# A change to a kernel

A Trainium2 kernel in raw Bass. Each change is traced through the code before it is run; then its result is given, and at the end why.

## The inputs

From the reference program:

~~~python
D_MODEL = 1024
BATCH = 1
SEQ = 128
DEPTH = 2
DEC_BATCH = 1
DEC_SEQ = 512
PAST_LEN = 128
GRID_W = 64
Q_BLOCK = 128
EPS = 1e-6
ROPE_THETA = 10000.0
N_MLA = (DEPTH + 1) // 2
N_GQA = DEPTH // 2
MLA_HEADS = 16
MLA_NOPE = 64
MLA_ROPE = 32
MLA_V = 64
Q_LORA = 384
KV_LORA = 256
KV_DIM = KV_LORA + MLA_ROPE
MLA_SCALE = 1.0 / math.sqrt(MLA_NOPE + MLA_ROPE)
GQA_HEADS = 16
GQA_KV_HEADS = 4
GQA_GROUP = GQA_HEADS // GQA_KV_HEADS
GQA_HEAD_DIM = 64
GQA_SCALE = 1.0 / math.sqrt(GQA_HEAD_DIM)
N_GROUPS = 4
EXPERTS_PER_GROUP = 4
N_EXPERTS = N_GROUPS * EXPERTS_PER_GROUP
TOP_K = 2
EXPERT_FF = 256
kernel_name = "hybrid_mla_gqa_hmoe_diffusion_step"
_drawn_inputs = setup_inputs
def setup_inputs(seed: int = 0) -> dict:
    key = jax.random.key(seed)
    ks = iter(jax.random.split(key, 40))
    f32 = jnp.float32
    D = D_MODEL
    def nrm(shape, scale):
        return scale * jax.random.normal(next(ks), shape, f32)
    def gain(shape):
        return 1.0 + 0.05 * jax.random.normal(next(ks), shape, f32)
    return {
        "x_prompt": nrm((BATCH, SEQ, D), 1.0),
        "x_sample": nrm((DEC_BATCH, DEC_SEQ, D), 1.0),
        "cache_mla": nrm((DEC_BATCH, N_MLA, PAST_LEN, KV_DIM), 1.0),
        "cache_gqa": nrm((DEC_BATCH, N_GQA, PAST_LEN, 2, GQA_KV_HEADS, GQA_HEAD_DIM), 1.0),
        "c": nrm((DEC_BATCH, D), 1.0),
        "c_ctx": nrm((D,), 1.0),
        "ada_w": nrm((DEPTH, D, 6 * D), 0.5 * D ** -0.5),
        "ada_b": nrm((DEPTH, 6 * D), 0.01),
        "norm_mix": gain((DEPTH, D)),
        "norm_ffn": gain((DEPTH, D)),
        "mla_w_dq": nrm((N_MLA, D, Q_LORA), D ** -0.5),
        "mla_q_norm": gain((N_MLA, Q_LORA)),
        "mla_w_uq": nrm((N_MLA, Q_LORA, MLA_HEADS * (MLA_NOPE + MLA_ROPE)), Q_LORA ** -0.5),
        "mla_w_dkv": nrm((N_MLA, D, KV_DIM), D ** -0.5),
        "mla_kv_norm": gain((N_MLA, KV_LORA)),
        "mla_w_uk": nrm((N_MLA, KV_LORA, MLA_HEADS, MLA_NOPE), KV_LORA ** -0.5),
        "mla_w_uv": nrm((N_MLA, KV_LORA, MLA_HEADS, MLA_V), KV_LORA ** -0.5),
        "mla_w_o": nrm((N_MLA, MLA_HEADS * MLA_V, D), (MLA_HEADS * MLA_V) ** -0.5),
        "gqa_w_qkv": nrm((N_GQA, D, (GQA_HEADS + 2 * GQA_KV_HEADS) * GQA_HEAD_DIM), D ** -0.5),
        "gqa_q_norm": gain((N_GQA, GQA_HEAD_DIM)),
        "gqa_k_norm": gain((N_GQA, GQA_HEAD_DIM)),
        "gqa_w_o": nrm((N_GQA, GQA_HEADS * GQA_HEAD_DIM, D), (GQA_HEADS * GQA_HEAD_DIM) ** -0.5),
        "moe_w_group": nrm((DEPTH, D, N_GROUPS), D ** -0.5),
        "moe_b_group": nrm((DEPTH, N_GROUPS), 0.01),
        "moe_w_expert": nrm((DEPTH, D, N_EXPERTS), D ** -0.5),
        "moe_b_expert": nrm((DEPTH, N_EXPERTS), 0.01),
        "moe_w_gate": nrm((DEPTH, N_EXPERTS, D, EXPERT_FF), D ** -0.5),
        "moe_w_up": nrm((DEPTH, N_EXPERTS, D, EXPERT_FF), D ** -0.5),
        "moe_w_down": nrm((DEPTH, N_EXPERTS, EXPERT_FF, D), EXPERT_FF ** -0.5),
        "final_norm": gain((D,)),
    }
def setup_inputs(seed=0):
    import zlib
    import numpy as np
    out = dict(_drawn_inputs(seed))
    spreads = {}
    factors = {'cache_mla': 4.451,
     'cache_gqa': 5.08,
     'ada_b': 3.662,
     'mla_q_norm': 8.0,
     'gqa_q_norm': 8.0,
     'moe_b_group': 5.744,
     'moe_b_expert': 8.0}
    for name, (base, spread) in spreads.items():
        noise = np.random.default_rng([zlib.crc32(name.encode()), seed]).standard_normal(out[name].shape)
        drawn = base * np.exp(spread * noise) if base else spread * noise
        out[name] = __import__('jax').numpy.asarray(drawn.astype(out[name].dtype))
    for name, factor in factors.items():
        out[name] = (out[name] * factor).astype(out[name].dtype)
    return out
~~~

## The kernel

This version passes the check below. Parts that the changes do not touch are left out, as marked.

~~~python
from contextlib import ExitStack
import numpy as np
import concourse.bass as bass
from concourse import mybir
F32 = mybir.dt.float32
I32 = mybir.dt.int32
ALU = mybir.AluOpType
ACT = mybir.ActivationFunctionType
AX = mybir.AxisListType
ds = bass.ds
P = 128
D = 1024
KD = D // P
NTILE = 5
LAT = NTILE - 1
NKEYT = 6
KEYS = NKEYT * P
LKEYS = 5 * P
EPS = 1e-6
HEADS = 16
PAIR = HEADS // 2
NOPE, ROPE, VD = 64, 32, 64
# ... lines 23 to 31 left out
TOK = NTILE * P
# ... lines 33 to 40 left out
SLOT = 4096
NSLOT = 4
HALF_SLOT = SLOT // 2
PER_PAIR = 2 * NTILE
STEPS = PAIR * PER_PAIR
NB = LKEYS // P
QW = 2 * P
GROUPS = PAIR * NTILE
# ... lines 49 to 51 left out
MIXED_AT = ({STEPS - 1: ((0, 1),), STEPS + 1: ((1, 2),)}, {GROUPS + 1: ((0, 1),)})
# ... lines 53 to 55 left out
AW = 384
ADA_START = 6
UKV_BEFORE = 13
# ... lines 59 to 71 stand in the diff
COPIED = ((1, 2, 2, 2, 3, 5), (1, 2, 3, 5))
COPIES = 6
UQ_COLS = HEADS * QD
ADA_AT = (2, 9)
# ... lines 76 to 82 stand in the diff
ROUNDS = (SLOT_TILES - RING_N - 1) // RING_N
LOOPED = RING_N * ROUNDS
# ... lines 85 to 87 left out
C_ID, C_PS, C_EPS, C_ONE = 0, P, P + 2, P + 4
C_TRI, C_CM = C_ONE + P, C_ONE + 2 * P
# ... lines 90 to 109 left out
C_END = C_IO + FED * P
MODC = 4 * KD
STATS = {"mix0": 0, "ffn0": 1, "mix1": 2, "ffn1": 3, "end": 4}
VB_COND, VB_QN, VB_BIAS, VB_GAIN, VB_END = 0, 16, 19, 35, 43
# ... lines 114 to 119 left out
XB = 32
XQ = P // XB
# ... lines 122 to 130 left out
R_PL = R_BEF + NTILE * NE
# ... lines 132 to 134 left out
def program(nc, ctx, A, O):
    def sb(name, cols, dt=F32):
        return ctx.enter_context(nc.sbuf_tensor(name, [P, cols], dt))
# ... lines 138 to 140 left out
    def S(name, layer=None):
        key = name if layer is None else f"{name}_{layer}"
        if key not in sems:
            sems[key] = ctx.enter_context(nc.semaphore(key))
        return sems[key]
    const = sb("const", C_END)
    X = sb("X", NTILE * D)
    colb = sb("colb", VB_END)
    cond = sb("cond", 2 * KD)
    modc = sb("modc", 2 * MODC)
    modt = sb("modt", P)
    mod_vec = sb("mod_vec", 2 * P + 1)
    qkn_row = sb("qkn_row", 2 * HD)
    rbias, rw = sb("rbias", 2 * NR), sb("rw", KD * RWC)
    ssq_half = sb("ssq_half", 1)
    table_of = sb("table_of", 1)
    ssq, rstd, st = sb("ssq", NTILE), sb("rstd", NTILE), sb("st", NTILE)
    k_turn = sb("k_turn", 2 * ROPE)
# ... lines 159 to 164 stand in the diff
    ends, rounds = plan[:, 4 * SLOT_TILES:4 * SLOT_TILES + NE], plan[:, 4 * SLOT_TILES + NE:]
    ps = ctx.enter_context(nc.psum_tensor("ps", [P, 8 * BANK], F32))
    slots = nc.dram_tensor("slot_rows", (ROWS, D), F32).ap()
    modraw = [nc.dram_tensor(f"mod_raw{l}", (ADA_G, 2, 6 * D), F32).ap() for l in range(2)]
    modrow = [nc.dram_tensor(f"mod_rows{l}", (2, 6, D), F32).ap() for l in range(2)]
    eps = const[:, C_EPS:C_EPS + 1]
    ident, ones, tri = const[:, C_ID:C_ID + P], const[:, C_ONE:C_ONE + P], const[:, C_TRI:C_TRI + P]
    def bank(b, n=BANK, at=0):
        return ps[:, b * BANK + at:b * BANK + at + n]
    def ring(at, n):
        return arena[:, at:at + n]
    def ar(at, n):
        return arena[:, RING + at:RING + at + n]
    def xt(t):
        return X[:, t * D:(t + 1) * D]
    w_wo0, w_wo1, w_uq = ring(0, SLOT), ring(SLOT, SLOT), ring(SLOT, 3 * UQ_COLS)
# ... lines 181 to 209 left out
    W_PT = ((ar(18944, NB * QW), ar(18944 + NB * QW, NB * QW)), (ring(12288, NB * QW), ring(12288 + NB * QW, NB * QW)))
    W_PP = ring(12288 + 2 * NB * QW, 2 * P)
    G_P = (ar(17664, LKEYS), ar(17664 + LKEYS, LKEYS), ring(15104, LKEYS), ring(15104 + LKEYS, LKEYS))
    oT = (ar(21120, PAIR * TOK), ar(21504, PAIR * TOK))
    mod_raw = (ar(26624, AW), ar(26624 + AW, AW))
    modg, zeros = ar(27392, ADA_G * P), ar(25216, D)
    vecb = modg[:, 0:P]
    e_h, e_hT, e_junk, e_r, e_row = ar(0, NTILE * D), ar(6144, 2 * D), ar(8192, D), ar(9216, 1024), ar(11776, 4 * D)
    e_LT = ar(10816, P)
    e_first = [ar(5120 + t * FED * P, FED * P) if t < LAT else ar(10944, FED * P) for t in range(NTILE)]
    e_chunks = [ar(15872 + t * D, D) for t in range(CHUNKED)]
    gate_m, norm_row = ar(11776, 2 * D), ar(13824, D)
    e_sil, e_hid, e_hidT = (ar(6144 + k * RING_N * FF, RING_N * FF) for k in range(3))
    e_xs, e_xsT, e_y = (ar(15872 + k * RING_N * D, RING_N * D) for k in range(3))
    gu_slot = (ring(2 * SLOT, SLOT), ring(3 * SLOT, SLOT), ring(0, SLOT))
    dn_slot = (ring(SLOT, HALF_SLOT), ring(SLOT + HALF_SLOT, HALF_SLOT), ar(25088, HALF_SLOT))
# ... lines 226 to 231 stand in the diff
        return 2 * (t % 4)
    def step(s):
# ... lines 234 to 250 left out
        half, at = divmod(it - 1, 2)
# ... lines 252 to 265 left out
        at = (s % 2) * 2 * BANK
# ... lines 267 to 279 left out
        at = m * TOK + it * P
        return oT[l][:, at:at + n * P]
    def ada_bank(j):
        return bank(6 + j % 2 if j < ADA_0 else 7, ADA_ITEMS[j][2])
    def ada_slot_of(j):
        return ADA_SLOT[j] if j < ADA_0 else 2 - (j - ADA_0) % 2
    def ada_at(j):
        return ada_slot[ada_slot_of(j)][:, 0:KD * ADA_ITEMS[j][2]]
    def ada_landed(j):
        s = ada_slot_of(j)
        return S(f"ada_landed{s}"), 32 * sum(ada_slot_of(i) == s for i in range(j + 1))
# ... lines 291 to 297 stand in the diff
        return 32 * sum(j % 2 == b for j in range(ADA_START, n))
    def mix_bank(it):
# ... lines 300 to 324 left out
    def load_rows(eng, l, row, u):
        for q in range(XQ):
            dst = split(e_xs[q * XB:(q + 1) * XB, nth(u, D)], P // XB)
            src = slots[ds(row, P), q * (D // XQ):(q + 1) * (D // XQ)].rearrange("(r b) c -> b r c", b=XB)
            eng.dma_start(dst, src).then_inc(S(f"xs_landed{u % RING_N}", l), 16)
    def rounds_needed(eng, l):
        eng.wait_ge(S("routed"), l + 1)
        return eng.value_load(rounds[0:1, 0:1], min_val=1, max_val=ROUNDS)
    first_inputs = [(vecb[0:VB_END], A["vec_b"]), (const[:, 0:C_ONE], A["const"][:, 0:C_ONE])]
# ... lines 334 to 340 stand in the diff
        late_inputs.append((rbias[:, l * NR + NE:(l + 1) * NR], A["moe_b_group"][l:l + 1, :].broadcast_to([P, NG])))
        late_inputs.append((rbias[:, l * NR:l * NR + NE], A["moe_b_expert"][l:l + 1, :].broadcast_to([P, NE])))
    block = ctx.enter_context(nc.Block())
    @block.sync
    def _(sp):
        def load(sem, dst, src, kk):
            n = src.shape[1]
            half = (kk + 1) // 2 * (n // kk)
            sp.dma_start(dst[:, 0:half], src[:, 0:half]).then_inc(sem, 16)
            sp.dma_start(dst[:, half:n], src[:, half:n]).then_inc(sem, 16)
        def load_ada(j):
            if ada_freed(j):
                sp.wait_ge(S("ada_made"), ada_freed(j))
            src = A["ada_w"][ADA_OFF[j]:ADA_OFF[j + 1]].rearrange("(p n) -> p n", p=P)
            load(ada_landed(j)[0], ada_at(j), src, KD)
        def in_pieces(sem, dst, src):
            for a in range(0, dst.shape[1], PIECE):
                sp.dma_start(dst[:, a:a + PIECE], src[:, a:a + PIECE]).then_inc(sem, 16)
        def load_gu(l, e):
            in_pieces(landed(("gu", l, e)), slot_of(("gu", l, e)), A["moe_gu"][l, e])
        def load_dn(l, e):
            in_pieces(landed(("dn", l, e)), slot_of(("dn", l, e)), A["moe_w_down"][l, e])
        def end_of(e):
            return sp.value_load(ends[0:1, e:e + 1], min_val=1, max_val=SLOT_TILES)
        def mod_fetch(l, part):
            for b in range(2):
                sp.wait_ge(S(f"mod_raw_out{b}"), raw_stored(b, ADA_PART[l, part]))
# ... lines 368 to 374 stand in the diff
                             modraw[l][:, v, a * P:b * P].rearrange("g (k p) -> k g p", p=P)).then_inc(S("mod_landed"), 16)
                at = (2 * l + v) * 6 * KD
# ... lines 377 to 388 stand in the diff
                    sp.dma_start(e_row[:, at:at + D], modrow[l][v, c:c + 1, :].broadcast_to([P, D])).then_inc(S("rows_e"), 16)
            sp.dma_start(rw[:], A["moe_router"][l]).then_inc(S("router_landed"), 16)
        def experts(l):
            if l == 0:
                sp.wait_ge(S("pv_done"), PV0)
            load_gu(l, 0)
            if l:
                sp.wait_ge(S("qk_ready"), NTILE + 2)
                rows_e_in(1)
                sp.wait_ge(S("pv_done"), wide_done(PAIR - 1, HALF[1]))
            load_gu(l, 1)
            sp.wait_ge(S("mixed"), NTILE * (l + 1))
# ... lines 401 to 405 left out
            sp.wait_ge(S("xs_landed2", l), 16 * XQ)
            load_dn(l, 2)
            sp.wait_ge(S("routed"), l + 1)
            for e in range(NE - RING_N):
                end = end_of(e)
                sp.wait_ge(S("gu_done", l), end)
                load_gu(l, e + RING_N)
                if e:
                    end = end_of(e - 1)
                    sp.wait_ge(S("y_done", l), end)
                    load_dn(l, e + RING_N - 1)
            end = end_of(NE - RING_N - 1)
            sp.wait_ge(S("y_done", l), end)
            load_dn(l, NE - 1)
            for v in range(2):
                sp.dma_start(gate_m[:, v * D:(v + 1) * D], modrow[l][v, 5:6, :].broadcast_to([P, D])).then_inc(S("gates_m"), 16)
            if l == 0:
                sp.dma_start(g_V[:, 0:NK], A["cache_gqa"][0, 0, :, 1].rearrange("t h d -> t (h d)")).then_inc(S("cache_landed"), 16)
                sp.dma_start(g_cache, A["cache_gqa"][0, 0, :, 0].rearrange("t h d -> t (h d)")).then_inc(S("cache_landed"), 16)
        def load_x(t):
            sp.dma_start(xt(t), A["x_sample"][0, (t - 1) * P:t * P, :]).then_inc(S(f"x_landed{t}"), 16)
# ... lines 427 to 439 left out
        sp.wait_ge(S("ada_made"), 1 + max(j for j in range(ADA_0) if ada_slot_of(j) in (3, 4)))
        load(S("uq_landed"), w_uq, A["mla_w_uq"], 3)
        sp.dma_start(q_sin, A["q_sin"]).then_inc(S("uq_landed"), 16)
        for j in range(ADA_0, ADA_ALL):
# ... lines 444 to 446 left out
            if j == ADA_0 + 3:
                mod_store(0)
        sp.wait_ge(S("ada_made"), 1 + max(j for j in range(ADA_ALL) if ada_slot_of(j) == 2))
        load(S("wo_landed", 0), w_wo0, A["mla_w_o"][0], KD)
        sp.wait_ge(S("made"), made_by(PAIR))
        load(S("wo_landed", 0), w_wo1, A["mla_w_o"][1], KD)
        rows_e_in(0)
        sp.wait_ge(S("ada_made"), ADA_ALL)
        experts(0)
        for b in range(3):
            name = (f"qkv{b}", 1, 0)
            if b < 2:
                end = end_of(NE - RING_N + b)
                sp.wait_ge(S("gu_done", 0), end)
            if b:
# ... lines 462 to 467 stand in the diff
        experts(1)
        for t in range(NTILE):
            sp.wait_ge(S("y_ready"), t + 1)
            dst = O[0][0] if t == 0 else O[1][0, (t - 1) * P:t * P, :]
            sp.dma_start(dst, y_rows[:, t * D:(t + 1) * D]).then_inc(S("results_stored"), 16)
        sp.wait_ge(S("results_stored"), 16 * NTILE)
    @block.gpsimd
    def _(pool):
        pool.wait_ge(S("projected"), 1)
        for dst, src in late_inputs:
            pool.dma_start(dst, src).then_inc(S("late_inputs"), 16)
# ... lines 479 to 486 left out
        for l in range(2):
# ... lines 488 to 507 left out
            for n, (t, high) in enumerate(GATHERS):
# ... lines 509 to 512 left out
                rows, at = (e_low[t], e_high[t])[high], 2 * t + high
                pool.indirect_dma_start(rows, None, slots, bass.IndirectOffsetOnAxis(ap=slot_i[:, at:at + 1], axis=0))\
                    .then_inc(S(f"gathered{t}"), 16)
# ... lines 516 to 522 stand in the diff
        act.wait_ge(S("cols_ready"), 1)
        act.activation(cond[:], colb[:, VB_COND:VB_COND + 2 * KD], ACT.Silu).then_inc(S("cond_ready"), 1)
        def square(t, junk):
            act.activation(junk, xt(t), ACT.Square, accum_out=ssq[:, t:t + 1])
            act.drain()
            root(t)
        def root(t, bias=eps):
            act.activation(st[:, t:t + 1], ssq[:, t:t + 1], ACT.Sqrt, scale=1.0 / D, bias=bias).then_inc(S("rooted"), 1)
        def mod_out(j):
            act.wait_ge(S("ada_made"), j + 1)
            if 2 <= j < ADA_START + 2:
                act.wait_ge(S("mod_summed"), j - 1)
            if j >= ADA_START + 2:
                act.wait_ge(S(f"mod_raw_out{j % 2}"), raw_stored(j % 2, j))
            l, at, w = ADA_ITEMS[j]
            raw = mod_raw[j % 2][:, 0:w]
            act.activation(raw, ada_bank(j), ACT.Copy).then_inc(S("ada_out"), 1)
            if j >= ADA_START:
                act.wait_ge(S("ada_out"), j + 1)
                for v in range(2):
                    act.dma_start(modraw[l][:, v, at:at + w], raw[v::ADA_Q]).then_inc(S(f"mod_raw_out{j % 2}"), 16)
        def mod_fetch(l, part):
            for b in range(2):
                act.wait_ge(S(f"mod_raw_out{b}"), raw_stored(b, ADA_PART[l, part]))
# ... lines 547 to 553 stand in the diff
                              modraw[l][:, v, a * P:b * P].rearrange("g (k p) -> k g p", p=P)).then_inc(S("mod_landed"), 16)
                at = (2 * l + v) * 6 * KD
                act.dma_start(mod_vec[v * k:(v + 1) * k, :], A["vec_m"][at + a:at + b]).then_inc(S("mod_landed"), 16)
        def rows_in(dst, l, c, v, sem):
            act.dma_start(dst, modrow[l][v, c:c + 1, :].broadcast_to([P, D])).then_inc(sem, 16)
        def exp(l, s):
            keys, b = step(s)[3], s % HEADS
            act.wait_ge(S("max_ready"), l * STEPS + s + 1)
            act.activation(split(pbuf(l, s, keys), 2 if keys > P else 1), scores(s, keys), ACT.Exp, bias=hst[:, b:b + 1],
                           accum_out=hsum[:, b:b + 1]).then_inc(S("exp_ready"), 1)
        def heads(hook):
            for s in range(STEPS + 2):
# ... lines 566 to 571 left out
                    turned = ps[:, 4 * BANK:4 * BANK + keys]
                    act.activation(pt_out_m(j), split(turned, NB) if it else turned, ACT.Copy).then_inc(S("pt_ready"), 1)
# ... lines 574 to 581 stand in the diff
                    exp(1, s)
                    hook(1, *divmod(s, PER_PAIR))
                for j in (2 * p - 2, 2 * p - 1) if p else ():
                    m, it, _, keys = step(j)
                    act.wait_ge(S("p_turned"), STEPS + j + 1)
# ... lines 587 to 596 left out
        def late_columns(l):
# ... lines 598 to 602 left out
            last.then_inc(S("cond_ready"), 1)
# ... lines 604 to 607 left out
        def query_out(m, c):
# ... lines 609 to 614 left out
            rows, cols = slice(h * ROPE, (h + 1) * ROPE), slice(h * TOK, (h + 1) * TOK)
            act.activation(m_qT[NOPE:QD, cols], q_cs[rows, :], ACT.Copy)
            act.activation(m_qT[QD:P, cols], q_sn[rows, :], ACT.Copy).then_inc(S("made_even"), 1)
        def hook(l, m, r):
            if l == 0 and m + 1 < PAIR and r in MAKE_AT[(m + 1) % 2]:
                i = MAKE_AT[(m + 1) % 2].index(r)
                kind = MAKES[(m + 1) % 2][i]
                if kind == "k":
                    key_out(m + 1, i)
# ... lines 624 to 630 stand in the diff
                if t >= 2:
                    act.wait_ge(S("logits_part"), NTILE * l + t - 1)
# ... lines 633 to 640 left out
                    act.activation(hT, ps[:, 0:D], ACT.Copy).then_inc(S("hT_out"), 1)
            def parts_out(t):
# ... lines 643 to 649 stand in the diff
                mod_fetch(1, 0)
            for t in range(NTILE + 2):
# ... lines 652 to 658 left out
                if t == LAT:
                    act.wait_ge(S("half_out"), l + 1)
                    act.activation(e_junk[:, 0:BANK], xt(LAT)[:, 0:BANK], ACT.Square, accum_out=ssq_half[:])
# ... lines 662 to 664 left out
                    act.activation(e_junk[:, BANK:D], xt(LAT)[:, BANK:D], ACT.Square, accum_out=ssq[:, LAT:NTILE])
# ... lines 666 to 675 left out
            def sil(t, u):
                act.wait_ge(S("gu_done", l), t + 1)
                act.activation(e_sil[:, nth(u, FF)], bank(gu_bank(u), FF), ACT.Silu).then_inc(S("sil_ready", l), 1)
# ... lines 679 to 749 left out
        for t in range(NTILE):
# ... lines 751 to 756 left out
            act.activation(pst[:, 4:6], pst[:, 0:2], ACT.Sqrt, bias=eps).then_inc(S("proj_squared", 0), 1)
# ... lines 758 to 777 left out
        def square_g(t):
            act.wait_ge(S("combined", 0), t + 1)
# ... lines 780 to 802 left out
        def root_g(n, a, b):
            act.wait_ge(S("proj_summed"), n)
            act.activation(pst[:, 20 + a:20 + b], pst[:, a:b], ACT.Sqrt, scale=1.0 / HD, bias=eps).then_inc(S("proj_root"), 1)
        turned_g(-1)
        for t in range(LAT):
# ... lines 808 to 818 left out
            squares_g(t, 0, HEADS + KVH)
            root_g(t + 1, 0, HEADS + KVH)
# ... lines 821 to 832 stand in the diff
        act.activation(g_V[:, LAT * NK:(LAT + 1) * NK], bank(4, NK, NK), ACT.Copy).then_inc(S("proj_out", 1), 1)
        root_g(NTILE, HEADS, HEADS + KVH)
# ... lines 835 to 843 left out
        root_g(NTILE + 2, HALF_HEADS, HEADS)
        act.activation(ssq_half[:], tri[:, 0:1], ACT.Exp)
# ... lines 846 to 852 stand in the diff
            act.activation(e_junk, ps[:, b * BANK:(b + 2) * BANK], ACT.Square, accum_out=ssq[:, t:t + 1])
            act.drain()
            root(t)
    @block.vector
    def _(dve):
        def settle():
            dve.drain()
        nc.vector.memset(ps[:, 5 * BANK:8 * BANK], 0.0)
        dve.wait_ge(S("cols_turned"), 1)
# ... lines 862 to 868 stand in the diff
            m = modt[0:rows, :]
            nc.vector.tensor_reduce(m, modg[0:rows].rearrange("p (g n) -> p n g", g=ADA_G), AX.X, ALU.add)
            settle()
            nc.vector.tensor_tensor(m, m, mod_vec[0:rows, 0:P], ALU.add)
            settle()
            nc.vector.scalar_tensor_tensor(m, m, mod_vec[0:rows, 2 * P:2 * P + 1], mod_vec[0:rows, P:2 * P],
                                           ALU.add, ALU.mult).then_inc(S("mod_ready"), 1)
            if part == 0:
                dve.wait_ge(S("mod_turned"), 1)
                nc.vector.tensor_copy(modc[:, MODC * l:MODC * (l + 1)], bank(4 - l, MODC))
                settle()
# ... lines 880 to 926 left out
        def peak(l, s):
            b = s % HEADS
            dve.wait_ge(S("scored"), l * STEPS + s + 1)
            nc.vector.tensor_reduce(hst[:, b:b + 1], scores(s, step(s)[3]), AX.XY, ALU.max, negate=True)\
                .then_inc(S("max_ready"), 1)
        def normalize(l, j):
            b, keys = j % HEADS, step(j)[3]
            dve.wait_ge(S("exp_ready"), l * STEPS + j + 1)
# ... lines 935 to 1008 left out
        def post_m(t):
            if t == 0:
                dve.wait_ge(S("inputs"), 16 * len(inputs))
            if t == 1:
                dve.wait_ge(S("late_inputs"), 16 * len(late_inputs))
# ... lines 1014 to 1064 left out
        def post_g(t):
            if t == LAT:
# ... lines 1067 to 1074 left out
                settle()
# ... lines 1076 to 1079 left out
            if t == 0:
# ... lines 1081 to 1083 left out
                settle()
                return
            for i in range(2):
                times(t, i, 0, HEADS)
# ... lines 1088 to 1093 stand in the diff
                    if l == 0:
                        row_stats("mix0", t + 2, t + 3)
                    elif t + 2 == LAT:
                        row_stats("mix1", LAT, NTILE)
                    norm(l, t + 2)
# ... lines 1099 to 1104 stand in the diff
        mod_cols(0, 0)
        row_stats("mix0", 1, 2)
# ... lines 1107 to 1178 left out
        def routing(l, feed):
# ... lines 1180 to 1195 left out
            src = nt
            for k, dst in ((1, cs), (2, c2), (4, cs), (8, c2)):
                nc.vector.tensor_copy(dst[:, 0:k], src[:, 0:k])
                op(nc.vector.tensor_tensor(dst[:, k:NE], src[:, k:NE], src[:, 0:NE - k], ALU.add))
                src = dst
# ... lines 1201 to 1241 left out
        def order_weights():
            rows = split(rt(R_PL, 2 * NTILE), NTILE)
            first, second = w_pair[:, 0:NTILE], w_pair[:, NTILE:]
# ... lines 1245 to 1352 left out
        def combine(t):
# ... lines 1354 to 1356 left out
            nc.vector.tensor_tensor(xt(t), xt(t), e_high[t], ALU.add).then_inc(S("combined", 0), 1)
# ... lines 1358 to 1388 left out
        heads_g(hook)
# ... lines 1390 to 1396 stand in the diff
        final(1)
# ... lines 1398 to 1403 left out
    def _(pe):
        mm = nc.tensor.matmul
        def turn(out, in_, rows=P):
            return nc.tensor.transpose(out, in_, ident[0:rows, 0:rows])
# ... lines 1408 to 1414 stand in the diff
            pe.wait_ge(*ada_landed(j))
            if 2 <= j < ADA_0:
                pe.wait_ge(S("ada_out"), j - 1)
            w = split(ada_at(j), KD)
            for r in range(KD // ADA_G):
                for g in range(ADA_G):
                    k = ADA_G * r + g
                    last = mm(ada_bank(j)[ADA_Q * g:ADA_Q * g + 2, :], c[:, k], w[:, k], start=r == 0, stop=r == KD // ADA_G - 1)
            last.then_inc(S("ada_made"), 1)
        def turn_mods(l):
            pe.wait_ge(S("mod_ready"), 2 * l)
            turn(bank(4 - l, MODC), modt[0:MODC, :], MODC).then_inc(S("mod_turned"), 1)
# ... lines 1427 to 1433 left out
        def project(l, t, parts, out_sem):
            pe.wait_ge(S("hT_ready"), NTILE * l + t + 1)
            if t == 0:
                pe.wait_ge(S("cond_ready"), 2 + l)
# ... lines 1438 to 1458 left out
        def first_mix(l, a, b):
            if a == 0:
                pe.wait_ge(S("wo_landed", l), 64)
                pe.wait_ge(S("oT_prompt"), (l + 1) * PAIR)
                pe.wait_ge(S("exp_ready"), (l + 1) * STEPS - 1)
# ... lines 1464 to 1468 left out
        def mix(l, it, part):
            if it == 1 and part == 0:
                pe.wait_ge(S("oT_latent"), PAIR + l * 2 * PAIR)
                pe.wait_ge(S("pt_ready"), (l + 1) * STEPS)
            if it >= 3 and part == 0:
                pe.wait_ge(S("mix_out"), l * NTILE + it - 1)
            if l == 0 and it == 2 and part == 2:
                pe.wait_ge(S("ada_out"), ADA_ALL)
            half, ks = part // 2, range(KD // 2 * (part % 2), KD // 2 * (part % 2 + 1))
# ... lines 1478 to 1480 left out
            if part == 1 and it == LAT:
                last.then_inc(S("half_mixed"), 1)
            if part == 3:
                last.then_inc(S("mixed"), 1)
        def spare_free(m, r):
            more = m + 1 < PAIR
# ... lines 1487 to 1493 stand in the diff
            def prompt(m):
                pe.wait_ge(S("pt_ready"), m * PER_PAIR + 2)
                spare_free(m, PROMPT_AT)
# ... lines 1497 to 1521 left out
            for s in range(STEPS + 4):
# ... lines 1523 to 1526 left out
                if 0 <= s - 2 < STEPS:
# ... lines 1528 to 1535 left out
                if s < STEPS:
                    hook(*divmod(s, PER_PAIR))
                m, r = divmod(s, PER_PAIR)
                if m < PAIR and r == PROMPT_AT:
                    prompt(m)
                if 0 < m < PAIR and r == LATENTS_AT:
# ... lines 1542 to 1550 stand in the diff
            g = STEPS
            def context(m):
                pe.wait_ge(S("pt_ready"), g + m * PER_PAIR + 2)
                if m:
                    pe.wait_ge(S("oT_latent"), PAIR + 2 * m)
# ... lines 1556 to 1561 left out
            def units(m, half, first, end):
                if first == 0:
                    pe.wait_ge(S("pt_ready"), g + m * PER_PAIR + 6 + 4 * half)
                    if half:
                        pe.wait_ge(S("oT_latent"), PAIR + 2 * m + 1)
                    else:
                        pe.wait_ge(S("oT_prompt"), PAIR + m + 1)
# ... lines 1569 to 1574 left out
            def turns(j):
# ... lines 1576 to 1586 left out
                first = turn(ps[:, turned_at(j + 1):turned_at(j + 1) + P], b[:, 0:P])
                first.then_inc(S("p_turned"), 1)
# ... lines 1589 to 1615 left out
        pe.wait_ge(S("cond_ready"), 1)
        def sum_parts(j):
            pe.wait_ge(S("ada_out"), j + 1)
# ... lines 1619 to 1643 left out
        def turn_queries_g(t, at, first=0, end=HEADS // 2):
# ... lines 1645 to 1660 left out
        def projection(l, parts, turn_keys, out_sem):
            if l:
                pe.wait_ge(*gathered(0, 0, 1))
                keep_busy(10, 2)
                pe.wait_ge(S("combined", 0), 1)
# ... lines 1666 to 1682 left out
        pe.wait_ge(S("ukv_landed"), 64)
        pe.wait_ge(S("turned_out", 0), NTILE - 1)
        pe.wait_ge(S("ada_out"), ADA_0)
        def make(m, i):
# ... lines 1687 to 1692 left out
            else:
                c = i % 2
                first = HEADS * NOPE + m // 2 * P if kind == "c" else m * P
# ... lines 1696 to 1709 left out
        for i in range(len(MAKES[0])):
            if i == 1:
                pe.wait_ge(S("turned_out", 0), NKEYT)
            if i == 2:
                pe.wait_ge(S("uq_landed"), 48)
# ... lines 1715 to 1719 left out
        def score_m(s):
# ... lines 1721 to 1727 left out
            first, w = (5 * P, P) if keys == P else (0, keys // 2)
            at = (h % 4) * TOK + it * P
            for c in range(keys // w):
                k = (h % 4) * KEYS + first + c * w
                last = mm(scores(s, keys)[:, c], m_qT[:, at:at + P], m_kT[:, k:k + w], start=True, stop=True)
            return last
        def hook(m, r):
            if m + 1 < PAIR and r in MAKE_AT[(m + 1) % 2]:
# ... lines 1736 to 1742 stand in the diff
        def experts(l):
            def turn_h(t):
# ... lines 1745 to 1765 left out
            def logits(t):
                pe.wait_ge(S("parts_out"), NTILE * l + t + 1)
                mm(bank(2, NR, P), e_LT, const[:, C_SEL:C_SEL + NR], start=True, stop=True).then_inc(S("logits"), 1)
            def rank(t):
# ... lines 1770 to 1775 left out
                if t == NTILE - 1:
                    mm(bank(0, NE), ones, before, start=True, stop=False)
                    mm(bank(0, NE), ones, M, start=False, stop=True).then_inc(S("counted"), 1)
            def feed_first(t, half):
# ... lines 1780 to 1785 left out
                for k in range(half * KD // 2, (half + 1) * KD // 2):
                    rows = e_chunks[late][:, k * P:(k + 1) * P] if late >= 0 else e_h[:, t * D + k:(t + 1) * D:KD]
# ... lines 1788 to 1903 left out
        def score_g(s):
# ... lines 1905 to 1907 left out
            first, w = (LKEYS // 2, P) if keys == P else (0, keys // 2)
# ... lines 1909 to 1913 left out
        def last_sums():
            def part(t, rows, first, end=False):
# ... lines 1916 to 1922 left out
            for n, (t, high) in enumerate(GATHERS):
# ... lines 1924 to 1928 left out
                if high:
                    last.then_inc(S("combined", 1), 1)
        def last_turns(batch):
            pe.wait_ge(S("qk_ready"), NTILE + 1 + batch)
            if batch:
                pe.wait_ge(S("pt_ready"), STEPS + PER_PAIR)
# ... lines 1935 to 1952 left out
        for f, at in ((np.cos, at_c), (np.sin, at_s)):
# ... lines 1954 to 1983 left out
def kernel(**inputs):
# ... lines 1985 to 1988 left out
    lay = {n: x for n, x in a.items() if n not in small}
    one, no = np.ones((KD, P), np.float32), np.zeros((KD, 1), np.float32)
    rows = []
# ... lines 1992 to 1998 left out
    lay["vec_b"] = np.concatenate([a["c_ctx"].reshape(-1, P), a["c"].reshape(-1, P), a["mla_q_norm"].reshape(-1, P),
                                   a["ada_b"][0].reshape(-1, P)[0:2 * KD], a["norm_mix"][0].reshape(-1, P)])
    uq = a["mla_w_uq"].reshape(QL, HEADS, QD)
    lay["mla_w_uq"] = by_partition(np.concatenate([uq[:, :, :NOPE].reshape(QL, -1), uq[:, :, NOPE:].reshape(QL, -1)], axis=1))
    lay["cache_pe_turned"] = np.ascontiguousarray(a["cache_mla"][0, 0, :, KVL:].reshape(P, ROPE // 2, 2)[..., ::-1].reshape(P, ROPE))
    lay["mla_w_uk"] = by_partition(a["mla_w_uk"].reshape(KVL, HEADS * NOPE))
    lay["mla_w_uv"] = by_partition(a["mla_w_uv"].reshape(KVL, HEADS * VD))
    lay["mla_w_dq"], lay["mla_w_dkv"] = by_partition(a["mla_w_dq"][0]), by_partition(a["mla_w_dkv"][0])
    lay["ada_w"] = np.concatenate([by_partition(a["ada_w"][l][:, at:at + w]).reshape(-1) for l, at, w in ADA_ITEMS])
    for n in ("mla_w_o", "gqa_w_qkv", "gqa_w_o"):
        lay[n] = np.stack([by_partition(a[n][0][:, c:c + BANK]) for c in range(0, a[n].shape[2], BANK)])
    up = np.stack([lay.pop(n).reshape(2, NE, P, KD, FF) for n in ("moe_w_gate", "moe_w_up")], axis=4)
    lay["moe_gu"] = np.ascontiguousarray(up.reshape(2, NE, P, SLOT))
    lay["moe_w_down"] = np.stack([np.stack([by_partition(a["moe_w_down"][l, e]) for e in range(NE)]) for l in range(2)])
    router = np.concatenate([lay.pop("moe_w_expert"), lay.pop("moe_w_group")], axis=2)
# ... lines 2014 to 2019 stand in the diff
    O = [nc.dram_tensor(f"out_{i}", s, F32, kind="ExternalOutput").ap() for i, s in enumerate(shapes)]
    with ExitStack() as ctx:
        program(nc, ctx, A, O)
    r = run_bass_kernel_spmd(nc, [{f"in_{n}": x for n, x in lay.items()}], core_ids=[0])
    return tuple(r.results[0][f"out_{i}"] for i in range(len(shapes)))
~~~

## The check

Each version is built for the chip and then run in the instruction-level simulator with its race detector on. The run must end, and the outputs must be finite and agree with the reference within bounds. A version can fail by a data race, a semaphore race, a deadlock, NaN or inf, wrong values, a read of memory that it has not written, or a refusal by the build. The simulator fills memory that was never written with NaN and refuses most reads of bytes that still belong to an earlier tile. The race detector takes semaphore waits and drains, with what follows from them, as order. Queue order serves between TensorE's matmuls and transposes, except in the row-tile case below; on another engine it does not order a compute instruction's write after an earlier compute instruction's read, whatever the distance. It also counts as data races, when nothing orders them, two engines on one PSUM bank and 32-partition quadrant, reads included; two matmuls from different row tiles of one tiling mode into one bank and quadrant; and two Pool instructions in which different Q7 cores both read or both write the same 16 partitions, the cores being counted from each operand's start partition. A wait on an engine's compute instruction covers its earlier compute instructions. Most reads of SBUF or PSUM bytes last written under another tensor's name are refused, padding included.

## Change 1, to the kernel above

~~~diff
--- before.py
+++ after.py
@@ -59,13 +59,14 @@
 BUSY_START = (8, 4, 6, 8, 0, 0)
 ADA_ITEMS = [(0, a, min(AW, 2 * D - a)) for a in range(0, 2 * D, AW)] + [(0, a, min(AW, 6 * D - a)) for a in range(2 * D, 6 * D, AW)]
 ADA_0 = len(ADA_ITEMS)
-ADA_ITEMS += [(1, a, AW) for a in range(0, 6 * D, AW)]
+ADA_ITEMS += [(1, a, min(AW, 5 * D - a)) for a in range(0, 5 * D, AW)]
 ADA_ALL = len(ADA_ITEMS)
 ADA_OFF = [D * sum(w for _, _, w in ADA_ITEMS[:j]) for j in range(ADA_ALL + 1)]
 ADA_PART = {(0, 1): ADA_0, (1, 0): ADA_0 + 6, (1, 1): ADA_ALL}
 ADA_FROM = (ADA_START, 8, 10, 12, 15, ADA_0)
 ADA_SLOT = (0, 1, 2, 3, 5, 6, 4, 0, 1, 2, 3, 4, 0, 1, 2, 0, 1)
-PART_ROWS = ((0, 2 * KD), (2 * KD, 6 * KD))
+PART_ROWS = (((0, 2 * KD), (2 * KD, 6 * KD)), ((0, 2 * KD), (2 * KD, 5 * KD)))
+GATES_AFTER = ((0, 3), (3, 6), (6, 8))
 KCH, QCH = KEYS // 2, TOK // 2
 MAKES = (("k", "k", "c", "c", "n", "n"), ("k", "k", "n", "n"))
 MAKE_AT = ((0, 1, 3, 6, 7, 8), (0, 1, 3, 6))
@@ -76,7 +77,6 @@
 PROMPT_AT = 4
 Q_TURN_AT = (0, NTILE + 1)
 LATENTS_AT = 2
-LAST_ADA = STEPS + 1
 NQ, NK = HEADS * HD, KVH * HD
 SCALE = (QD ** -0.5, HD ** -0.5)
 RING_N = 3
@@ -159,6 +159,7 @@
     hst, hsum, hinv = sb("hst", HEADS), sb("hsum", HEADS), sb("hinv", HEADS)
     pst = sb("pst", 2 * (HEADS + KVH))
     arena = sb("arena", ARENA)
+    gate_bias, gate_out = sb("gate_bias", 2 * KD), sb("gate_out", 2 * KD)
     slot_i = sb("slot_i", 2 * NTILE, I32)
     plan = sb("plan", 4 * SLOT_TILES + NE + 1, I32)
     first_row, gu_at, dn_at, weights_of = (plan[:, k * SLOT_TILES:(k + 1) * SLOT_TILES] for k in range(4))
@@ -226,6 +227,10 @@
     e_low = [ar(t * D, D) for t in range(NTILE)]
     e_high = [ar(NTILE * D + t * D, D) for t in range(3)] + [ring(SLOT + HALF_SLOT + t * D, D) for t in range(2)]
     w_pair = e_r[:, R_W:R_W + 2 * NTILE]
+    cond_row, gate_junk = ar(11776, 2 * D), ring(6144, 2 * D)
+    gate_w = (ring(SLOT, D), ring(SLOT + D, D))
+    def gate_landed(b):
+        return (S("uq_landed"), 48 + 16 * (b // 2 + 1)) if b % 2 else (S("ukv_landed"), 64 + 16 * (b // 2 + 1))
     def gathered(l, t, high):
         return S(f"gathered{t}"), 32 * l + 16 * high + 16
     def sum_bank(t):
@@ -291,7 +296,7 @@
     def ada_freed(j):
         return max((i + 1 for i in range(j) if ada_slot_of(i) == ada_slot_of(j)), default=0)
     def ada_in(l, m):
-        return [ADA_0 + 2 * m, ADA_0 + 2 * m + 1] if l == 0 else []
+        return [j for j in (ADA_0 + 2 * m, ADA_0 + 2 * m + 1) if j < ADA_ALL] if l == 0 else []
     def ada_between(t):
         return range(ADA_FROM[t], ADA_FROM[t + 1])
     def raw_stored(b, n):
@@ -334,7 +339,7 @@
     inputs = [(m_key[:, 0:KV], A["cache_mla"][0, 0]),
               (k_turn[:, ROPE:2 * ROPE], A["cache_pe_turned"]),
               (kvn_row, A["mla_kv_norm"][0:1, :].broadcast_to([P, KVL]))]
-    late_inputs = [(const[:, C_ONE:], A["const"][:, C_ONE:]),
+    late_inputs = [(const[:, C_ONE:], A["const"][:, C_ONE:]), (gate_bias[:], A["gate_bias"]),
                    (qkn_row[:, 0:HD], A["gqa_q_norm"][0:1, :].broadcast_to([P, HD])),
                    (qkn_row[:, HD:2 * HD], A["gqa_k_norm"][0:1, :].broadcast_to([P, HD]))]
     for l in range(2):
@@ -368,7 +373,7 @@
             n = 2 * l + part - 1
             if n:
                 sp.wait_ge(S("mod_ready"), n)
-            a, b = PART_ROWS[part]
+            a, b = PART_ROWS[l][part]
             k = b - a
             for v in range(2):
                 sp.dma_start(split(modg[v * k:(v + 1) * k], ADA_G),
@@ -377,12 +382,12 @@
                 sp.dma_start(mod_vec[v * k:(v + 1) * k, :], A["vec_m"][at + a:at + b]).then_inc(S("mod_landed"), 16)
         def mod_store(l):
             sp.wait_ge(S("mod_ready"), 2 * l + 1)
-            k = 4 * KD
+            k = PART_ROWS[l][1][1] - 2 * KD
             for v in range(2):
-                sp.dma_start(modrow[l][v, 2:6].rearrange("c (k p) -> (c k) p", p=P), modt[v * k:(v + 1) * k, :])\
+                sp.dma_start(modrow[l][v, 2:2 + k // KD].rearrange("c (k p) -> (c k) p", p=P), modt[v * k:(v + 1) * k, :])\
                     .then_inc(S("mod_stored"), 16)
         def rows_e_in(l):
-            sp.wait_ge(S("mod_stored"), 32 * (l + 1))
+            sp.wait_ge(S("mod_stored"), 32 + 64 * l)
             for v in range(2):
                 for n, c in ((0, 4), (1, 3)):
                     at = (2 * v + n) * D
@@ -462,6 +467,15 @@
                 sp.wait_ge(*gathered(0, 0, 1))
             in_pieces(landed(name), slot_of(name), A["gqa_w_qkv"][b])
         mod_store(1)
+        for b in range(KD):
+            if b < 2:
+                sp.wait_ge(S("combined", 0), NTILE)
+            else:
+                sp.wait_ge(S("gates_made"), b - 1)
+            sp.dma_start(gate_w[b % 2], A["gate_w"][b]).then_inc(gate_landed(b)[0], 16)
+        sp.wait_ge(S("gates_made"), KD + 1)
+        for v in range(2):
+            sp.dma_start(modrow[1][v, 5].rearrange("(b p) -> p b", p=P), gate_out[:, v * KD:(v + 1) * KD], allow_slow_non_contiguous=True).then_inc(S("mod_stored"), 16)
         sp.wait_ge(S("projected"), NTILE + NTILE)
         load(S("wo_landed", 1), w_wo0, A["gqa_w_o"][0], KD)
         load(S("wo_landed", 1), w_wo1, A["gqa_w_o"][1], KD)
@@ -516,7 +530,7 @@
     @block.scalar
     def _(act):
         for dst, src in first_inputs:
-            act.dma_start(dst, src).then_inc(S("first_inputs"), 16)
+            act.dma_start(dst, src).then_inc(S("act_loaded"), 16)
         act.dma_start(xt(0), A["x_prompt"][0]).then_inc(S("x_landed0"), 16)
         for dst, src in inputs:
             act.dma_start(dst, src).then_inc(S("inputs"), 16)
@@ -547,7 +561,7 @@
             n = 2 * l + part - 1
             if n:
                 act.wait_ge(S("mod_ready"), n)
-            a, b = PART_ROWS[part]
+            a, b = PART_ROWS[l][part]
             k = b - a
             for v in range(2):
                 act.dma_start(split(modg[v * k:(v + 1) * k], ADA_G),
@@ -574,8 +588,6 @@
                 if s < STEPS:
                     exp(0, s)
                     hook(0, *divmod(s, PER_PAIR))
-                if s == LAST_ADA:
-                    mod_out(ADA_ALL - 1)
         def heads_g(hook):
             for p in range(GROUPS + 1):
                 for s in (2 * p, 2 * p + 1) if p < GROUPS else ():
@@ -624,7 +636,7 @@
                 if kind == "n":
                     query_out(m + 1, i - len(MAKES[(m + 1) % 2]) + 2)
             for j, at in zip(ada_in(l, m), ADA_AT):
-                if r == at and j < ADA_ALL - 1:
+                if r == at:
                     mod_out(j)
         def experts(l):
             def hT_out(t):
@@ -643,7 +655,7 @@
                 act.wait_ge(S("logits_part"), NTILE * l + t + 1)
                 act.activation(e_LT, bank(2, P), ACT.Copy).then_inc(S("parts_out"), 1)
             act.wait_ge(S("pv_done"), wide_done(PAIR - 1, HALF[1]) if l else PV0)
-            act.wait_ge(S("mod_stored"), 32 * (l + 1))
+            act.wait_ge(S("mod_stored"), 32 + 64 * l)
             for v in range(2):
                 rows_in(gate_a[:, v * D:(v + 1) * D], l, 2, v, S("gates_a"))
             if l == 0:
@@ -821,12 +833,17 @@
             if t == 0:
                 act.wait_ge(S("qk_ready"), 1)
                 act.dma_start(O[3][0, 0, :, 0].rearrange("t h d -> t (h d)"), g_qk[:, NQ:NQ + NK]).then_inc(S("state_stored"), 16)
+                for v in range(2):
+                    act.dma_start(cond_row[:, v * D:(v + 1) * D], A["cond_rows"][v:v + 1].broadcast_to([P, D])).then_inc(S("act_loaded"), 16)
                 act.wait_ge(S("proj_out", 1), 1)
                 act.dma_start(O[3][0, 0, :, 1].rearrange("t h d -> t (h d)"), g_V[:, 5 * NK:6 * NK]).then_inc(S("state_stored"), 16)
             else:
                 turned_g(t - 1)
                 if t == 1:
                     act.wait_ge(S("state_stored"), 48)
+                    act.wait_ge(S("act_loaded"), 16 * len(first_inputs) + 32)
+                    act.activation(cond_row, cond_row, ACT.Silu).then_inc(S("cond_ready"), 1)
+                    act.activation(table_of[:], ones[:, 0:1], ACT.Sqrt)
         act.wait_ge(S("last_keys"), 1)
         heads_out(LAT, HEADS, HEADS + KVH).then_inc(S("heads_out"), 1)
         squares_g(LAT, HEADS, HEADS + KVH)
@@ -846,7 +863,7 @@
         act.wait_ge(S("turned_out", 1), NKEYT)
         heads_g(hook)
         experts(1)
-        act.dma_start(norm_row, A["final_norm"].unsqueeze(0).broadcast_to([P, D])).then_inc(S("final_landed"), 16)
+        act.dma_start(norm_row, A["final_norm"].unsqueeze(0).broadcast_to([P, D])).then_inc(S("act_loaded"), 16)
         for t in range(NTILE):
             act.wait_ge(S("combined", 1), t + 1)
             b = sum_bank(t)
@@ -862,7 +879,7 @@
         nc.vector.tensor_copy(colb[:], bank(4, VB_END)).then_inc(S("cols_ready"), 1)
         def modulation(l, part):
             n = 2 * l + part
-            rows = 2 * (PART_ROWS[part][1] - PART_ROWS[part][0])
+            rows = 2 * (PART_ROWS[l][part][1] - PART_ROWS[l][part][0])
             dve.wait_ge(S("mod_landed"), 64 * n)
             if n == 2:
                 dve.wait_ge(S("mod_stored"), 32)
@@ -1088,6 +1105,18 @@
                 times(t, i, HEADS, ALL_HEADS)
             settle()
             rope_g(t, 0, ALL_HEADS)
+        def gate_sums(first, end):
+            for b in range(first, end):
+                dve.wait_ge(*gate_landed(b))
+                if b == 0:
+                    dve.wait_ge(S("cond_ready"), 4)
+                for v in range(2):
+                    last = nc.vector.scalar_tensor_tensor(gate_junk[:, v * D:(v + 1) * D], gate_w[b % 2], 1.0, cond_row[:, v * D:(v + 1) * D], ALU.mult, ALU.mult,
+                                                          accum_out=gate_out[:, v * KD + b:v * KD + b + 1])
+                last.then_inc(S("gates_made"), 1)
+                settle()
+            if end == KD:
+                nc.vector.tensor_tensor(gate_out[:], gate_out[:], gate_bias[:], ALU.add).then_inc(S("gates_made"), 1)
         def projection(l, post):
             for t in range(NTILE):
                 if t + 2 < NTILE and (t or l == 0):
@@ -1099,6 +1128,8 @@
                 if t + 1 < NTILE and (t or l == 0):
                     mod_cols(l, t + 1)
                 post(t)
+                if l and 0 < t < LAT:
+                    gate_sums(*GATES_AFTER[t - 1])
         row_stats("mix0", 0, 1)
         norm(0, 0)
         first_columns()
@@ -1390,7 +1421,7 @@
         experts(1)
         for n in range(6):
             gate_next(n)
-        dve.wait_ge(S("final_landed"), 16)
+        dve.wait_ge(S("act_loaded"), 16 * len(first_inputs) + 48)
         final(0)
         gate_next(6)
         gate_next(7)
@@ -1408,7 +1439,7 @@
         def keep_busy(n, b):
             for _ in range(n):
                 mm(bank(b, P), ident, ident, start=True, stop=True)
-        pe.wait_ge(S("first_inputs"), 16 * len(first_inputs))
+        pe.wait_ge(S("act_loaded"), 16 * len(first_inputs))
         turn(bank(4, VB_END), vecb[0:VB_END], VB_END).then_inc(S("cols_turned"), 1)
         def ada(j):
             c = cond[:].rearrange("p (v k) -> p k v", v=2)
@@ -1487,7 +1518,7 @@
             done = made_until(m + 1, r) if more else 0
             pe.wait_ge(S("made_out"), made_by(m + 1, done))
             pe.wait_ge(S("made_even"), COPIES * (m + 1) + (COPIED[(m + 1) % 2][done - 1] if done else 0))
-            pe.wait_ge(S("ada_out"), ADA_0 + 2 * m + sum(at < r for at in ADA_AT))
+            pe.wait_ge(S("ada_out"), min(ADA_ALL, ADA_0 + 2 * m + sum(at < r for at in ADA_AT)))
             if m + (r > PROMPT_AT):
                 pe.wait_ge(S("oT_prompt"), m + (r > PROMPT_AT))
         def heads(score, v_of, hook):
@@ -1542,9 +1573,6 @@
                     latents(m - 1)
                 if s % 2 == 0 and s >= (PAIR - 1) * PER_PAIR + 6:
                     last_latents((s - 4 - (PAIR - 1) * PER_PAIR) // 2)
-                if s == LAST_ADA:
-                    spare_free(PAIR - 1, ADA_AT[1])
-                    ada(ADA_ALL - 1)
                 for a, b in MIXED_AT[0].get(s, ()):
                     first_mix(0, a, b)
         def heads_g(score, v_of, last_turns):
@@ -1736,7 +1764,7 @@
                 spare_free(m, r)
                 make(m + 1, MAKE_AT[(m + 1) % 2].index(r))
             for j, at in zip(ada_in(0, m), ADA_AT):
-                if r == at and j < ADA_ALL - 1:
+                if r == at:
                     spare_free(m, r)
                     ada(j)
         heads(score_m, lambda h, j: m_V[:, j * D + h * VD:j * D + (h + 1) * VD], hook)
@@ -2014,6 +2042,9 @@
     router = np.concatenate([router, np.zeros((2, D, RWC - NR), np.float32)], axis=2)
     lay["moe_router"] = np.stack([by_partition(router[l]) for l in range(2)])
     lay["const"], lay["q_sin"] = constants()
+    lay["gate_w"] = np.ascontiguousarray(a["ada_w"][1][:, 5 * D:6 * D].T).reshape(KD, P, D)
+    lay["gate_bias"] = np.ascontiguousarray(np.tile(a["ada_b"][1][5 * D:6 * D].reshape(KD, P).T, (1, 2)))
+    lay["cond_rows"] = np.concatenate([a["c_ctx"].reshape(1, D), a["c"].reshape(1, D)])
     nc = bacc.Bacc("TRN2", target_bir_lowering=False, num_devices=1)
     A = {n: nc.dram_tensor(f"in_{n}", x.shape, mybir.dt.from_np(x.dtype), kind="ExternalInput").ap() for n, x in lay.items()}
     shapes = ((1, P, D), (1, LAT * P, D), (1, 1, P, KV), (1, 1, P, 2, KVH, HD))
~~~

### Trace

1. The diff in order.
 - ADA items of layer 1 stop at 5*D; `PART_ROWS` becomes per layer; `GATES_AFTER` is added and `LAST_ADA` dropped.
 - New SBUF tensors `gate_bias` and `gate_out`; views `cond_row`, `gate_junk`, `gate_w`; helper `gate_landed` on `ukv_landed`/`uq_landed`.
 - `ada_in` is filtered; `late_inputs` grows by one.
 - SP: `PART_ROWS[l]`, `mod_store` width, `rows_e_in` wait, `gate_w` loads and `gate_out` stores.
 - Act: `first_inputs` renamed `act_loaded`, last `mod_out` removed, `mod_stored` wait changed, `cond_row` load and Silu, `norm_row` on `act_loaded`.
 - DVE: row count, `gate_sums`, final wait.
 - PE: first wait, `min` in `spare_free`, last `ada` removed.
 - Host: three new arrays.

2. Item counts. The first run gives 6 items (2048 columns), the second 11 (4096), so `ADA_0`=17. Layer 1 gives ceil(5120/384)=14, the last at 4992 with width 128, so `ADA_ALL`=31. `ada_in(0,0)`=[17,18], `ada_in(0,6)`=[29,30], `ada_in(0,7)`=[]. Every item is thus made in the hook and `mod_out` on Act follows the same list. Item 30 fills `bank(7,128)`, and Act copies 128 columns to modraw 4992:5120. The host concatenates by the same `ADA_ITEMS`, so offsets match.

3. Does the dropped tail item strand a wait? `spare_free` at m=7 would ask 17+14+sum, up to 32; `min(ADA_ALL, ...)` holds it at 31. At m=6, r=2 it asks 29, which items 0..28 supply. PE's `ada_out >= ADA_ALL` and SP's `ada_made >= ADA_ALL` both ask 31. The slot-2 wait picks j=29 (29-17 is even), and j=30 is in slot 1, as the old last item was. These close.

4. Modulation of layer 1, part 1. `PART_ROWS[1][1]`=(16,40): k=24, rows=48, and modraw reads end at 40*128=5120, exactly the written columns. `mod_vec` gets 24 rows per v. `mod_store(1)` has k=24 and `2:2 + k // KD` = 2:5, three rows of 8 chunks. Four DMAs still make 64 per `mod_landed` step.

5. `mod_stored`: 32 from layer 0, 32 from `mod_store(1)`, 32 from the gate rows, 96 in all. `32 + 64 * l` asks 32 and 96, full totals at each use. DVE's `mod_stored >= 32` at n == 2 precedes the `mod_ready` of 3 that releases `mod_store(1)`, so later increments cannot meet it. SP passes 96 in `rows_e_in(1)` before it reads `modrow[1][v,5:6]` into `gate_m`, so the DRAM row has landed.

6. `act_loaded`: two first inputs give 32, which PE awaits. The cond rows come only after `qk_ready`, long past that wait, and bring 64; Act awaits 32+32. The final norm brings 80, and DVE awaits 32+48. Each wait is the total of what can have been issued. The Trainium skill warns that DMAs in flight sharing a semaphore can fill one another's count; here every wait needs all of them.

7. Gate loads. Even b uses `ukv_landed` at 80, 96, 112, 128; odd b uses `uq_landed` at 64, 80, 96, 112, above the old totals 64 and 48. For b=2, SP waits `gates_made >= 1`, meaning b=0 is consumed; b=3 waits 2; b=7 waits 6. One load per parity is in flight, and each DVE wait is exact. The old PE waits of 64 and 48 occur before layer 0 attention.

8. Memory of the gate loads. `gate_w` is ring 4096:6144, formerly `dn_slot[0]`; `gate_junk` is ring 6144:8192, formerly `dn_slot[1]` and `e_high[3:5]`. The first load waits `combined >= 5`, which is after DVE's reads of e_high, and these follow the gathers after the experts. DVE reaches the junk write only after `gate_landed(0)`, which inherits that. The three `gu_slot` views, the usual expert slots, lie at ring 0, 8192 and 12288, though the qkv `slot_of` line is left out. Afterwards `w_wo1` rewrites ring 4096, but SP has passed `gates_made >= 9` first. Closed for the printed users.

9. `gate_sums` trips: t=1 does b=0..2, t=2 does 3..5, t=3 does 6,7 and the bias add. Eight increments and one more make 9, as SP asks. Within one b the two v write different halves and different accumulator columns; `settle()` drains before the next b and before the add. The inputs are two SBUF tensors starting at partition 0, one quadrant. `gate_bias` arrives under `late_inputs`, awaited in `post_m(1)` by `len`.

10. Can `cond_ready` stall it? Counts are 1, then 2 and 3 from `late_columns`, then 4 from the Silu. Act reaches the Silu at the end of iteration t=1, after `root_g(2)`, `turned_g(0)` and `state_stored` 48. DVE asks for it after `post(1)`. By the count, `proj_summed` 2 belongs to tile 1, whose sums `post_g(1)` makes; the increment line is left out. `turned_g(0)` needs tile 0's turns; PE's tile 2 has its columns before `post(1)`. No printed cycle appears.

11. Does `combined` reach 5 before `gate_sums(0,3)`? The calls of `combine` are left out. In `projection` the printed body has none, so they come before it or in a hidden post; layer 1 skips trip 0's norm, which suits a prelude. This remains unproved.

12. `cond_row` is ar 11776:13824, the bytes of `gate_m`. The load waits `qk_ready >= 1`, covering DVE's earlier readers of `gate_m`. The next writer there, `rows_e_in(1)`, follows `gates_made` 9 on SP, so all reads by DVE are over. Whether some hidden layer 1 view lies there cannot be seen. The in-place Silu follows the landed wait; the dummy Sqrt into `table_of` restores the table.

13. Values. `gate_w[b][p]` is column 5120+128b+p of ada_w; DVE dots it with silu of c_ctx, then c, the order of `vec_b`. `gate_bias` puts ada_b at [p,b], tiled for v. The store "(b p) -> p b" puts p,b at 128b+p. It is a slow pattern but within the descriptor limit: 1024 elements over 16 engines. Growth is 128 bytes per partition.

14. Weighing: counts, values and reuse agree wherever printed. The riskiest new access is the write of `gate_junk` and `gate_w` over e_high and dn bytes, closed by `sp.wait_ge(S("combined", 0), NTILE)`. What remains is a stall over hidden `combine` calls or a hidden alias of `cond_row`. A pass is the forecast.

Verdict before the run: it passes the check (chance of passing: 77 in 100).

### Result

The version passed the check.

## Why change 1 passed

A near version failed with a data race:

~~~text
RaceCondition: Single-core race (core 0)
WRITE(arena) without proper synchronization with prior op WRITE(arena) which is DVE instruction #735, but this WRITE is only synchronized with DVE instructions through #734.
[cut]
~~~

From that version to this one:

~~~diff
--- before.py
+++ after.py
@@ -228,5 +228,5 @@
     e_high = [ar(NTILE * D + t * D, D) for t in range(3)] + [ring(SLOT + HALF_SLOT + t * D, D) for t in range(2)]
     w_pair = e_r[:, R_W:R_W + 2 * NTILE]
-    cond_row, gate_junk = ar(11776, 2 * D), ring(6144, D)
+    cond_row, gate_junk = ar(11776, 2 * D), ring(6144, 2 * D)
     gate_w = (ring(SLOT, D), ring(SLOT + D, D))
     def gate_landed(b):
@@ -1112,9 +1112,9 @@
                     dve.wait_ge(S("cond_ready"), 4)
                 for v in range(2):
-                    last = nc.vector.scalar_tensor_tensor(gate_junk, gate_w[b % 2], 1.0, cond_row[:, v * D:(v + 1) * D], ALU.mult, ALU.mult,
+                    last = nc.vector.scalar_tensor_tensor(gate_junk[:, v * D:(v + 1) * D], gate_w[b % 2], 1.0, cond_row[:, v * D:(v + 1) * D], ALU.mult, ALU.mult,
                                                           accum_out=gate_out[:, v * KD + b:v * KD + b + 1])
                 last.then_inc(S("gates_made"), 1)
+                settle()
             if end == KD:
-                settle()
                 nc.vector.tensor_tensor(gate_out[:], gate_out[:], gate_bias[:], ALU.add).then_inc(S("gates_made"), 1)
         def projection(l, post):
~~~

The change was most easily broken in `gate_sums`. Its two `scalar_tensor_tensor` instructions per b follow each other on the vector engine with no wait or drain between them, and each must write an elementwise product that nobody reads.

The printed line keeps these writes apart by giving them `gate_junk[:, v * D:(v + 1) * D]`, 1024 columns each of the 2048 at ring 6144. Their accumulators also go to separate columns of `gate_out`. The `settle()` after the increment then drains before the next b reuses the same halves, and before the bias add reads `gate_out`.

The near version had one `gate_junk` of D columns for both v, and a `settle()` only under `if end == KD`. Its message reports a WRITE(arena) that follows a WRITE(arena) by DVE #735 while being ordered only through #734. `gate_junk` is an arena view, so the pair is likely the v=1 write against the v=0 write just before it.

The rule comes from the check as stated and from the message: on the vector engine queue order alone does not order two writes to the same bytes; a wait or a drain does. Both edits are needed. The wide buffer covers the pair inside one b, and the drain covers the next b.

The trace in hindsight. The forecast was right. Step 9 decided it: it names the two halves and the drain before the next b, which are what differs from the racing version; the separate accumulator columns, which it also names, are the same in both.

Step 8 rested on the left-out `slot_of` line, step 10 on left-out increments of `proj_summed`, step 11 on the left-out calls of `combine`, and step 12 on unseen layer 1 views over `cond_row`. The pass settles these for the simulator: no stall occurred and no unordered alias was reported. Behaviour on the chip: not run.

To carry over. When a change adds back-to-back vector instructions that dump an unused result into scratch, check that each has its own bytes until a drain or wait, both within one loop trip and from one trip to the next.
